# A change to a kernel

A Trainium2 kernel in raw Bass for eight cores. Each change is traced through the code before it is run; then its result is given, and at the end why.

## The inputs

From the reference program:

~~~python
D_MODEL = 1024
BATCH = 8
SEQ = 2048
DEPTH = 1
DEC_BATCH = 128
DEC_SEQ = 8
PAST_LEN = 16384
PAGE_SIZE = 128
MIX_WIDTH = D_MODEL
CONV_DIM = MIX_WIDTH // 2
CONV_GROUPS = 8
CONV_K = 3
HEADS_B = 8
HEAD_DIM_B = (MIX_WIDTH - CONV_DIM) // HEADS_B
CHUNK_DIM = HEADS_B * HEAD_DIM_B
CHUNK = 128
D_FF = ((8 * D_MODEL // 3 + 127) // 128) * 128
PLE_DIM = 256
IN_COLS = 3 * CONV_DIM + 2 * CHUNK_DIM
EPS = 1e-6
kernel_name = "hymba_conv_gmlp_macaron_step"
def setup_inputs(seed: int = 0) -> dict:
    key = jax.random.key(seed)
    ks = iter(jax.random.split(key, 40))
    f32 = jnp.float32
    def nrm(shape, scale):
        return jax.random.normal(next(ks), shape, f32) * scale
    def gain(shape):
        return 1.0 + 0.05 * jax.random.normal(next(ks), shape, f32)
    d = {}
    d["x_prompt"] = nrm((BATCH, SEQ, D_MODEL), 1.0)
    d["x_sample"] = nrm((DEC_BATCH, DEC_SEQ, D_MODEL), 1.0)
    d["p_prompt"] = nrm((DEPTH, BATCH, SEQ, PLE_DIM), 1.0)
    d["p_sample"] = nrm((DEPTH, DEC_BATCH, DEC_SEQ, PLE_DIM), 1.0)
    d["state_conv"] = nrm((DEPTH, DEC_BATCH, CONV_K - 1, CONV_DIM), 1.0)
    d["ffn1_pre_g"] = gain((DEPTH, D_MODEL))
    d["ffn1_post_g"] = gain((DEPTH, D_MODEL))
    d["ffn1_w_gate"] = nrm((DEPTH, D_MODEL, D_FF), D_MODEL ** -0.5)
    d["ffn1_w_up"] = nrm((DEPTH, D_MODEL, D_FF), D_MODEL ** -0.5)
    d["ffn1_w_down"] = nrm((DEPTH, D_FF, D_MODEL), D_FF ** -0.5)
    d["mix_pre_g"] = gain((DEPTH, D_MODEL))
    d["mix_post_g"] = gain((DEPTH, D_MODEL))
    d["w_in"] = nrm((DEPTH, D_MODEL, IN_COLS), D_MODEL ** -0.5)
    d["conv_w"] = nrm((DEPTH, CONV_K, CONV_DIM), CONV_K ** -0.5)
    d["v_norm_g"] = gain((DEPTH, HEADS_B, HEAD_DIM_B))
    d["w_s"] = nrm((DEPTH, HEADS_B, CHUNK, CHUNK), CHUNK ** -0.5)
    d["b_s"] = 1.0 + nrm((DEPTH, HEADS_B, CHUNK), 0.1)
    d["out_g_a"] = gain((DEPTH, CONV_DIM))
    d["out_g_b"] = gain((DEPTH, CHUNK_DIM))
    d["w_out"] = nrm((DEPTH, MIX_WIDTH, D_MODEL), MIX_WIDTH ** -0.5)
    d["ffn2_pre_g"] = gain((DEPTH, D_MODEL))
    d["ffn2_post_g"] = gain((DEPTH, D_MODEL))
    d["ffn2_w_gate"] = nrm((DEPTH, D_MODEL, D_FF), D_MODEL ** -0.5)
    d["ffn2_w_up"] = nrm((DEPTH, D_MODEL, D_FF), D_MODEL ** -0.5)
    d["ffn2_w_down"] = nrm((DEPTH, D_FF, D_MODEL), D_FF ** -0.5)
    d["ple_w_gate"] = nrm((DEPTH, D_MODEL, D_MODEL), D_MODEL ** -0.5)
    d["ple_w_proj"] = nrm((DEPTH, PLE_DIM, D_MODEL), PLE_DIM ** -0.5)
    d["ple_post_g"] = gain((DEPTH, D_MODEL))
    return d
~~~

## The kernel

This version passes the check below. Parts that the changes do not touch are left out, as marked.

~~~python
import numpy as np
import concourse.bass as bass
import concourse.mybir as mybir
from concourse.bass_utils import run_bass_kernel_spmd
F32 = mybir.dt.float32
BF16 = mybir.dt.bfloat16
AF = mybir.ActivationFunctionType
ALU = mybir.AluOpType
AX = mybir.AxisListType
NCORES = 8
D = 1024
FF = 2816
NFF = 22
SEQ = 2048
NSAMP = 128
NTOK = SEQ + NSAMP
WMAX = 1152
PLE = 256
EPS = 1e-6
NSLOT = 8
SLOT_EL = 4096
HALF = SLOT_EL // 2
NFILL = 44
# ... lines 24 to 27 left out
NGC = 32
F_GU = (0, 24)
F_DOWN = (11, 35)
# ... lines 31 to 36 stand in the diff
        self.known, self.at, self.n, self.step = known, {}, 0, step
    def up(self, *key):
        self.n += self.step
        self.at[key] = self.n
        return self.sem, self.step
    def done(self, *key):
        return self.sem, self.known[key] if self.known is not None else 1
    def all(self):
        return self.sem, self.known["all"] if self.known is not None else 1
class Pass:
    def __init__(self, idx, rows, tiles, sample):
# ... lines 48 to 53 stand in the diff
    def tile_of(self, b):
        return [ti for ti in range(self.nt) if b in self.blocks(ti)][0]
    def split(self, ti):
# ... lines 57 to 69 stand in the diff
]
D1, WO, D2 = range(3)
def turn_no(p, st, b):
    return (0, 27)[p] + st * PASSES[p].nb + b
def build_program(known):
    nc = bass.Bass("TRN2", target_bir_lowering=False)
    def din(name, shape):
        return nc.dram_tensor(name, list(shape), F32, kind="ExternalInput").ap()
    def dout(name, shape):
        return nc.dram_tensor(name, list(shape), F32, kind="ExternalOutput").ap()
    x_d = din("x", [NTOK, D])
    xT_d = din("xT", [128, 8 * NTOK])
    pT_d = din("pT", [128, 2, NTOK])
# ... lines 83 to 86 left out
    w_d = din("w", [NFILL, 128, SLOT_EL])
# ... lines 88 to 96 left out
    nT_t = nc.alloc_sbuf_tensor("nT", [128, 8, WMAX], BF16)
    big_t = nc.alloc_sbuf_tensor("big", [128, 2 * BIGF], BF16)
    ring_t = nc.alloc_sbuf_tensor("ring", [128, NSLOT, SLOT_EL], BF16)
    gain_t = nc.alloc_sbuf_tensor("gains", [128, 3, D], F32)
    zsc_t = nc.alloc_sbuf_tensor("zsc", [128, 2, D], F32)
    sg_t = nc.alloc_sbuf_tensor("sg", [128, 2, 512], F32)
    nbr_t = nc.alloc_sbuf_tensor("nbr", [128, 2, 8, 128], BF16)
# ... lines 104 to 108 left out
    st_t = nc.alloc_sbuf_tensor("st", [128, 16, 4], F32)
# ... lines 110 to 115 left out
    def tally(name, step=1):
        tallies[name] = t = Tally(nc, name, None if known is None else known[name], step)
        return t
    slot_in = [[tally("slot%d_%d" % (i, hf), 16) for hf in range(2)] for i in range(NSLOT)]
    gain_in = [tally("gain%d" % i, 16) for i in range(3)]
    turn_in = [tally("turn%d" % i, 16) for i in range(2)]
    h_in = [tally("h%d" % b, 16) for b in range(9)]
    xt_in = [[tally("xt%d_%d" % (i, c), 16) for c in range(2)] for i in range(3)]
# ... lines 124 to 126 left out
    pt_in = tally("pT", 16)
    small_out = tally("small", 16)
    vo_out = tally("vo", 16)
    y_out = [tally("y%d" % b, 16) for b in range(9)]
    pool_set = tally("pool_set")
    pe_xstat = tally("pe_xstat")
    pe_gu = tally("pe_gu")
    pe_tok = tally("pe_tok")
    pe_mix = tally("pe_mix")
    pe_stat = tally("pe_stat")
    pe_emb = tally("pe_emb")
# ... lines 138 to 144 left out
    dve_x = tally("dve_x")
    dve_gu = tally("dve_gu")
    dve_post = tally("dve_post")
    dve_pre = tally("dve_pre")
    dve_conv = tally("dve_conv")
    dve_mix = tally("dve_mix")
    dve_v = tally("dve_v")
# ... lines 152 to 157 stand in the diff
    def bank_ap(i):
        return ps[i // 2][:, 512 * (i % 2):512 * (i % 2) + 512]
    def bank_of(*key):
        return bank_ap(where(*key))
    def pair_of(*key):
        return ps[where(*key) // 2]
    bigf = big_t[:].bitcast(F32)
    hmid = big_t[:, 0:NFF * WMAX].rearrange("p (j s) -> p j s", j=NFF)
    ZR, YAB, MIXO = 0, 4608, 9216
    pT_v = bigf[:, 12672:12672 + 1152].bitcast(BF16).rearrange("p (k s) -> p k s", k=2)
# ... lines 168 to 189 left out
        return gain_t[:, i % 3, :]
    def gcol(i):
        return gc_t[:, i:i + 1]
# ... lines 193 to 199 stand in the diff
            return k8(bigf[:, 4096:6144].bitcast(BF16))
        return nT_t[:, :, c0:c0 + w]
    sg_flat = sg_t[:].rearrange("p a s -> p (a s)")
# ... lines 203 to 216 left out
    def h8(ap):
        return ap.rearrange("p (h d) -> p h d", h=8)
    def v_no(P, b):
# ... lines 220 to 232 stand in the diff
        free = [None] * 8
        def bank(key, freed):
            i = ring["n"] % 8
            ring["n"] += 1
            if free[i] is not None:
                pe.wait_ge(*free[i])
# ... lines 239 to 241 left out
        def pair(key, freed):
            i = (ring["n"] + 1) // 2 % 4
            ring["n"] = 2 * i + 2
            for j in (2 * i, 2 * i + 1):
                if free[j] is not None and (j % 2 == 0 or free[j] != free[j - 1]):
                    pe.wait_ge(*free[j])
            free[2 * i] = free[2 * i + 1] = freed
            place[key] = 2 * i
            return bank_ap(2 * i), bank_ap(2 * i + 1)
# ... lines 251 to 253 left out
        def x_stat(p, ti):
            c0, w = PASSES[p].tiles[ti]
            freed = act_x.done("ln", p, ti) if p == 1 and ti == 0 else dve_x.done("apply", p, ti, 7)
# ... lines 257 to 266 left out
        def gate_up(P, ffn):
            p = P.idx
            seen = set()
            for s, ti in P.gu_units(ffn):
                c0, w = P.tiles[ti]
                f = 44 * p + F_GU[ffn] + s
                for jj in range(2):
                    j = 2 * s + jj
                    wg = k8(slot(f)[:, 2048 * jj:2048 * jj + 1024])
# ... lines 276 to 282 stand in the diff
                    for k in range(8):
                        if ffn == 0 and ti not in seen:
                            pe.wait_ge(*dve_x.done("apply", p, ti, k))
                        ins = pe.matmul(out[:, 0:w], wg[:, k, :], nT_t[:, k, c0:c0 + w], start=(k == 0), stop=(k == 7))
                    seen.add(ti)
                    ins.then_inc(*pe_gu.up("g", p, ffn, j, ti))
                    out = bank(("u", p, ffn, j, ti), dve_gu.done(p, ffn, j, ti))
                    for k in range(8):
                        ins = pe.matmul(out[:, 0:w], wu[:, k, :], nT_t[:, k, c0:c0 + w], start=(k == 0), stop=(k == 7))
                    ins.then_inc(*pe_gu.up("u", p, ffn, j, ti))
                if p == 0 and ffn == 0 and (s, ti) == (2, 0):
                    x_stat(0, 2)
# ... lines 295 to 303 stand in the diff
                    for hf, out in enumerate(outs):
                        o = (k % 4) * 1024 + 512 * hf
                        ins = pe.matmul(out, lhs(k), slot(f0 + k // 4)[:, o:o + 512], start=(k == 0), stop=(k == nk - 1))
                    if k == nk - 1:
                        ins.then_inc(*pe_tok.up(*key))
                    elif k % 4 == 3:
                        ins.then_inc(*pe_tok.up("slot", f0 + k // 4))
                return
            for hf, out in enumerate(outs):
                for k in range(nk):
                    if first and hf == 0 and k % 4 == 0:
                        landed(f0 + k // 4)
                    o = (k % 4) * 1024 + 512 * hf
                    ins = pe.matmul(out, lhs(k), slot(f0 + k // 4)[:, o:o + 512], start=(k == 0), stop=(k == nk - 1))
# ... lines 318 to 329 stand in the diff
            out = bank((kind, p, ti, c), freed)
            if ti == 0 and c == 0:
                landed(44 * p + f)
# ... lines 333 to 336 left out
            ins.then_inc(*pe_mix.up(kind, p, ti, c))
# ... lines 338 to 388 left out
        def out_projection(P):
            p = P.idx
            for b in range(P.nb):
                outs = pair(("tok", p, WO, b), dve_post.done("scale", p, WO, b))
# ... lines 393 to 398 left out
        def gate(P, b, final):
            p = P.idx
            outs = pair(("gate", p, b), act_ple.done("sig", p, b))
# ... lines 402 to 404 left out
        def embed(P, b):
            p = P.idx
            outs = pair(("emb", p, b), dve_ple.done("prod half", 1, 7, 1) if (p, b) == (1, 7) else dve_ple.done("prod", p, b))
# ... lines 408 to 416 left out
        def gate_by_halves(P, b):
            p = P.idx
            outs = pair(("gate", p, b), act_ple.done("sig half", p, b, 1))
            pe.wait_ge(*turn_in[turn_no(p, D2, b) % 2].done(turn_no(p, D2, b)))
            for hf, out in enumerate(outs):
# ... lines 422 to 425 left out
                ins.then_inc(*pe_tok.up("gate half", p, b, hf))
        pe.wait_ge(*pool_set.done("ones"))
        warm_up(110)
        x_stat(0, 0)
        warm_up(70)
        x_stat(0, 1)
# ... lines 432 to 441 stand in the diff
                    for b in grp:
                        gate(P, b, b == 8)
                        if b == 3:
# ... lines 445 to 457 left out
    def act_program():
        act = nc.scalar
        def ladder(t, key, s, c, n):
            act.wait_ge(*t.done("sum", *key))
            act.activation(out=s[:, 1:2], in_=s[:, 0:1], func=AF.Ln, bias=c * EPS,
                           scale=c / n).then_inc(*t.up("ln", *key))
            act.wait_ge(*t.done("ln", *key))
            act.activation(out=s[:, 2:3], in_=s[:, 1:2], func=AF.Exp, scale=-0.5).then_inc(*t.up("rstd", *key))
        def x_square(p, ti):
            X = k8(XT[p, ti])
            sqt = x_sq_at(p, ti)
            for i in range(4):
# ... lines 470 to 473 left out
                elif i == 0:
                    act.wait_ge(*xt_in[ti][0].done(p))
                act.activation(out=sqt[:, 2 * i:2 * i + 2, :], in_=X[:, 2 * i:2 * i + 2, :],
                               func=AF.Square).then_inc(*act_x.up("sq", p, ti, i))
        def x_rstd(p, ti):
            w = PASSES[p].tiles[ti][1]
            src = bank_of("x", p, ti)[:, 0:w]
            dst = gain(NGAIN + GMPRE)[:, 0:512] if (p, ti) == (1, 0) else src
            act.wait_ge(*pe_xstat.done(p, ti))
            act.activation(out=dst, in_=src, func=AF.Ln, bias=EPS, scale=0.5).then_inc(*act_x.up("ln", p, ti))
            act.wait_ge(*act_x.done("ln", p, ti))
# ... lines 485 to 491 stand in the diff
                for jj in range(2):
                    j = 2 * s + jj
                    act.wait_ge(*pe_gu.done("g", p, ffn, j, ti))
                    if n % 2 in prior:
                        act.wait_ge(*dve_gu.done(*prior[n % 2]))
                    act.activation(out=sg_t[:, n % 2, 0:w], in_=bank_of("g", p, ffn, j, ti)[:, 0:w],
                                   func=AF.Silu).then_inc(*act_silu.up(p, ffn, j, ti))
# ... lines 499 to 505 left out
                    x_square(1, 1)
                if p == 1 and ffn == 0 and (s, ti) == (1, 0):
# ... lines 508 to 518 stand in the diff
            act.wait_ge(*pe_tok.done(p, st, b))
            act.activation(out=junk_of(b, j0), in_=k8(pair_of("tok", p, st, b)[:]), func=AF.Square,
                           accum_out=s[:, 0:1]).then_inc(*act_post.up("sum", p, st, b))
            ladder(act_post, (p, st, b), s, c, D)
        def pre(P, st, b):
            p = P.idx
            s = stat_pre[p, st, b]
            t = turn_no(p, st, b)
            act.wait_ge(*dve_post.done("h", p, st, b))
            if t >= 2:
                act.wait_ge(*turn_in[t % 2].done(t - 2))
            act.activation(out=nbr_t[:, t % 2, :, :], in_=h_t[:, b, :], func=AF.Square,
                           accum_out=s[:, 0:1]).then_inc(*act_pre.up("sum", p, st, b))
            ladder(act_pre, (p, st, b), s, 1.0, D)
        def stat_rstd(P, ti, half):
# ... lines 534 to 541 left out
            act.activation(out=dst, in_=bank_of("stat", p, ti, half)[:, 0:w], func=AF.Ln, bias=EPS,
                           scale=1.0).then_inc(*act_mix.up("ln", p, ti, half))
# ... lines 544 to 554 left out
        def mixer(P):
            p = P.idx
            for ti in range(P.nt):
# ... lines 558 to 568 left out
                for c in range(4):
                    act.wait_ge(*dve_conv.done("z", p, ti, c))
                    ins = act.activation(out=yab[:, c, c0:c0 + wp], in_=z[:, c, 2:2 + wp], func=AF.Copy,
                                         scale=gcol(CW + 8 + c))
# ... lines 573 to 640 left out
        def embedding_final(P):
# ... lines 642 to 654 left out
            for hf in range(2):
                cols = slice(512 * hf, 512 * hf + 512)
# ... lines 657 to 661 left out
            for hf in range(2):
                cols = slice(512 * hf, 512 * hf + 512)
# ... lines 664 to 666 left out
                if hf == 0:
                    act.wait_ge(*act_ple.done("sum half", p, 7, 0))
                    act.activation(out=q[:, 0:1], in_=q[:, 0:1], func=AF.Copy, bias=EPS,
                                   scale=1.0 / D).then_inc(*act_ple.up("mean half", p, 7))
            act.wait_ge(*act_ple.done("sum half", p, 7, 1))
            act.activation(out=q[:, 2:3], in_=q[:, 1:2], func=AF.Ln, bias=q[:, 0:1],
                           scale=1.0 / D).then_inc(*act_ple.up("ln", p, 7))
            act.wait_ge(*act_ple.done("ln", p, 7))
            act.activation(out=q[:, 3:4], in_=q[:, 2:3], func=AF.Exp, scale=-0.5).then_inc(*act_ple.up("rstd", p, 7))
        act.wait_ge(*pool_set.done("ones"))
        act.activation(out=st_t[:, 0, 0:1], in_=ones_t[:, 0:1], func=AF.Ln)
        for ti in range(2):
            x_square(0, ti)
            x_rstd(0, ti)
# ... lines 681 to 686 stand in the diff
            mixer(P)
            act.wait_ge(*vo_out.done(p))
            stat_rstd(P, P.nt - 1, 1)
            for b in range(P.nb):
                post(P, WO, b, 1.0, 0)
# ... lines 692 to 697 stand in the diff
                embedding_first(P)
            else:
                embedding_final(P)
# ... lines 701 to 703 left out
        for P in PASSES:
# ... lines 705 to 724 left out
    def zsc_owner(P, ti):
        b = P.nb - 1
        return b if b % 2 == ti % 2 else b - 1
    def dve_program():
# ... lines 729 to 731 left out
        def tt(out, in0, in1, op=ALU.mult):
            return dve.tensor_tensor(out=out, in0=in0, in1=in1, op=op)
        def x_apply(p, ti):
            c0, w = PASSES[p].tiles[ti]
            X = k8(XT[p, ti])
            r = gain(NGAIN + GMPRE)[:, 0:512] if (p, ti) == (1, 0) else bank_of("x", p, ti)
            dve.wait_ge(*act_x.done("rstd", p, ti))
            for k in range(8):
                stt(nT_t[:, k, c0:c0 + w], X[:, k, :], gcol(CG1 + k), r[:, 0:w]).then_inc(*dve_x.up("apply", p, ti, k))
        def rooms_free(j):
            for x in range(j * 576 // 1024, (j * 576 + 575) // 1024 + 1):
                if x < 4:
                    dve.wait_ge(*y_out[x].done(0, x))
                elif 8 <= x < 11:
# ... lines 746 to 756 stand in the diff
                        rooms_free(j)
# ... lines 758 to 776 stand in the diff
            s = stat_post[p, st, b]
            room = zsc_t[:, b % 2, :]
# ... lines 779 to 790 stand in the diff
            dve.wait_ge(*dve_post.done("scale", p, st, b))
            dve.wait_ge(*act_post.done("rstd", p, st, b))
            if st == D1:
                dve.wait_ge(*h_in[b].done(p, b))
            stt(h_t[:, b, :], room, s[:, 2:3], h_t[:, b, :], ALU.mult, ALU.add).then_inc(*dve_post.up("h", p, st, b))
        def pre(P, st, b):
            p = P.idx
            g = NGAIN * p + (GMPRE if st == D1 else G2PRE)
            t = turn_no(p, st, b)
            dve.wait_ge(*act_pre.done("rstd", p, st, b))
            if b == 0:
                dve.wait_ge(*gain_in[g % 3].done(g))
            stt(nbr_t[:, t % 2, :, :], k8(h_t[:, b, :]), stat_pre[p, st, b][:, 2:3],
                k8(gain(g))).then_inc(*dve_pre.up(p, st, b))
# ... lines 805 to 955 left out
        def embedding_final(P):
# ... lines 957 to 977 left out
            for hf, cols in enumerate(halves):
                dve.wait_ge(*dve_ple.done("zg half", p, 7, hf))
                ins = stt(gb_cols(7, cols), zg_of(7)[:, cols], stat_ple[p, 7][:, 3:4], h_t[:, 7, cols], ALU.mult, ALU.add)
                ins.then_inc(*dve_ple.up("y half", p, 7, hf))
        X = k8(XT[0, 0])
        for i in (1, 3):
            dve.wait_ge(*xt_in[0][i // 2].done(0))
            x2 = X[:, 2 * i:2 * i + 2, :]
            tt(x_sq_at(0, 0)[:, 2 * i:2 * i + 2, :], x2, x2).then_inc(*dve_x.up("sq", 0, 0, i))
        dve.wait_ge(*gcol_in.all())
        x_apply(0, 0)
# ... lines 989 to 994 stand in the diff
            mixer(P)
            norm_apply(P, P.nt - 1)
            for b in range(P.nb):
                post(P, WO, b, GMPOST)
# ... lines 999 to 1004 stand in the diff
            if P.idx == 0:
                embedding_first(P)
            else:
                embedding_final(P)
    def pool_program():
        pool = nc.gpsimd
        def freed(f):
            p, i = divmod(f, NFILL)
# ... lines 1013 to 1020 stand in the diff
                    pool.wait_ge(*pe_tok.done(p, (D1, D2)[ffn], nb - 1))
            if F_C <= i <= F_U and i != F_V:
# ... lines 1023 to 1049 stand in the diff
        set_up(pool.memset(ones_t[:], 1.0 / 512.0), "ones")
        set_up(pool.memset(mask_v, 1.0), "mask")
        set_up(pool.affine_select(out=mask_v, in_=mask_v, compare_op=ALU.is_ge, fill=0.0, base=0,
# ... lines 1053 to 1056 left out
        set_up(pool.affine_select(out=mbd3, in_=mbd3, compare_op=ALU.is_ge, fill=0.0, base=7,
                                  pattern=[[8, 16], [0, 8]], channel_multiplier=-1), "block high")
        set_up(pool.affine_select(out=mbd_v, in_=mbd_v, compare_op=ALU.is_ge, fill=0.0, base=0,
# ... lines 1060 to 1095 stand in the diff
            c0, w = PASSES[p].tiles[ti]
            o = 8 * (c0 if p == 0 else WMAX + c0)
            n = 8 * w // parts
            for i in range(parts):
                sp.dma_start(out=XT[p, ti][:, i * n:(i + 1) * n],
                             in_=xT_d[:, o + i * n:o + (i + 1) * n]).then_inc(*xt_in[ti][i].up(p))
        def x_load(p, b):
            r = PASSES[p].rows[b]
            sp.dma_start(out=h_t[:, b, :], in_=x_d[r:r + 128, :]).then_inc(*h_in[b].up(p, b))
# ... lines 1105 to 1107 left out
        def turn(p, st, b):
            t = turn_no(p, st, b)
            sp.wait_ge(*dve_pre.done(p, st, b))
            if t >= 1:
                sp.wait_ge(*turn_in[(t - 1) % 2].done(t - 1))
            sp.dma_start(out=nT_t[:, :, b * 128:(b + 1) * 128], in_=nbr_t[:, t % 2, :, :],
                         transpose=True).then_inc(*turn_in[t % 2].up(t))
        def store(P, b):
            r = P.rows[b]
            sp.wait_ge(*dve_ple.done("y", P.idx, b))
            sp.dma_start(out=y_d[r:r + 128, :], in_=gb(b)).then_inc(*y_out[b].up(P.idx, b))
# ... lines 1119 to 1128 stand in the diff
        for b in range(3):
            x_load(0, b)
        sp.dma_start(out=wst_v, in_=wsT_d).then_inc(*const_in.up("ws"))
        sp.dma_start(out=wss_v, in_=wsS_d).then_inc(*const_in.up("wss"))
        sp.dma_start(out=sct_t[:], in_=sc_d).then_inc(*const_in.up("sc"))
        for hf in range(2):
# ... lines 1135 to 1139 left out
        for P in PASSES:
# ... lines 1141 to 1209 left out
    def cols(v, n):
        return v.reshape(n, 128).T
# ... lines 1212 to 1274 left out
~~~

## The check

Each version is built for the chip and then run in the instruction-level simulator with its race detector on. The run must end, and the outputs must be finite and agree with the reference within bounds. A version can fail by a data race, a semaphore race, a deadlock, NaN or inf, wrong values, a read of memory that it has not written, or a refusal by the build. The simulator fills memory that was never written with NaN and refuses most reads of bytes that still belong to an earlier tile.

## Change 1, to the kernel above

~~~diff
--- before.py
+++ after.py
@@ -31,6 +31,13 @@
 F_C, F_H, F_V, F_B, F_U = 17, 18, 19, 20, 21
 F_OUT, F_GATE, F_EMB = 22, 41, 43
 ONE_HALF = (16, 40, 43)
+LAST_PAIR = NFF // 2 - 1
+SLOT = ([0, 1, 2, 3] * 2 + [0, 1, 2] + [3, 0, 1, 2, 4, 5] + [6, 7, 3, 0, 1, 2, 4]
+        + [5, 6, 7, 3] * 2 + [5, 6, 7] + [3, 5, 6, 7, 0, 1] + [2, 4, 1]
+        + [3, 5, 6, 7] * 2 + [3, 5, 6] + [7, 3, 5, 6, 2, 4] + [0, 1, 7, 3, 5, 6, 2]
+        + [4, 0, 1, 7] * 2 + [4, 0, 1] + [7, 4, 0, 1, 2, 3] + [5, 6, 3])
+WSUM = {(0, 0): (4, 5), (0, 1): (2, 4), (1, 0): (2, 4), (1, 1): (5, 6)}
+TSUM = {(0, 0): 6, (0, 1): 0, (1, 0): 0, (1, 1): 2}
 class Tally:
     def __init__(self, nc, name, known, step=1):
         self.sem = nc.alloc_semaphore(name)
@@ -48,6 +55,9 @@
         self.idx, self.rows, self.tiles, self.sample = idx, rows, tiles, sample
         self.nb, self.nt = len(rows), len(tiles)
         self.kept = len(rows) - 1
+        self.half = 64 * len(rows)
+        self.nsub = 2 if self.half > 512 else 1
+        self.sw = self.half // self.nsub
     def blocks(self, ti):
         c0, w = self.tiles[ti]
         return list(range(c0 // 128, (c0 + w) // 128))
@@ -57,13 +67,17 @@
         c0, w = self.tiles[ti]
         smp = self.sample is not None and self.sample in self.blocks(ti)
         return c0, w, (w - 128 if smp else w), smp
+    def heads(self, ffn):
+        return 2 if ffn else 3
     def gu_units(self, ffn):
-        heads = range(3)
         if self.idx == 0 and ffn == 0:
-            order = [(0, 0), (0, 1), (1, 0), (1, 1), (2, 0), (2, 1), (0, 2), (1, 2), (2, 2)]
-        else:
-            order = [(s, ti) for ti in range(self.nt) for s in heads]
-        return order + [(s, ti) for s in range(3, NFF // 2) for ti in range(self.nt)]
+            return [(0, 0), (0, 1), (1, 0), (1, 1), (2, 0), (2, 1), (0, 2), (1, 2), (2, 2)]
+        return [(s, ti) for ti in range(self.nt) for s in range(self.heads(ffn))]
+    def st_units(self, ffn):
+        return [(s, q) for s in range(self.heads(ffn), NFF // 2) for q in range(self.nsub)]
+    def cols(self, half, q):
+        o = half * self.half + q * self.sw
+        return slice(o, o + self.sw)
 PASSES = [
     Pass(0, [128 * b for b in range(8)] + [SEQ], [(0, 384), (384, 384), (768, 384)], 8),
     Pass(1, [1024 + 128 * b for b in range(8)], [(0, 512), (512, 512)], None),
@@ -152,6 +166,10 @@
     dve_norm = tally("dve_norm")
     dve_ple = tally("dve_ple")
     dve_const = tally("dve_const")
+    pe_st = tally("pe_st")
+    act_st = tally("act_st")
+    dve_st = tally("dve_st")
+    dve_sum = tally("dve_sum")
     place = {}
     def where(*key):
         return known["place"][key] if known is not None else 0
@@ -193,7 +211,34 @@
     def k8(ap):
         return ap.rearrange("p (k s) -> p k s", k=8)
     def slot(f):
-        return ring_t[:, f % NSLOT, :]
+        return ring_t[:, SLOT[f], HALF if f % NFILL == F_EMB else 0:]
+    def landings(f):
+        if f % NFILL == F_EMB:
+            return [slot_in[SLOT[f]][1]]
+        return slot_in[SLOT[f]][0:1 if f % NFILL in ONE_HALF else 2]
+    def halves_of(f):
+        v = slot(f).rearrange("p (j m h s) -> p m j h s", j=2, m=2, h=2)
+        return v[:, :, 0, 0, :], v[:, :, 1, 0, :], v[:, :, 0, 1, :], v[:, :, 1, 1, :]
+    def wsum(p, ffn, s, i):
+        r = ring_t[:, WSUM[p, ffn][s % 2], :]
+        return r[:, 1024 * (i - 1):1024 * i].rearrange("p (m s) -> p m s", m=2)
+    def tsum(P, ffn, i):
+        if i == 2:
+            return nT_t[:, 0:4, P.half:2 * P.half]
+        r = ring_t[:, TSUM[P.idx, ffn]:TSUM[P.idx, ffn] + 2, :].rearrange("p a s -> p (a s)")
+        o = {1: 0, 3: 1, 4: 2}[i] * 4 * P.half
+        return r[:, o:o + 4 * P.half].rearrange("p (k s) -> p k s", k=4)
+    nbr_f = nbr_t[:].rearrange("p a k s -> p (a k s)").bitcast(F32)
+    pT_f = bigf[:, 12672:12672 + 1152]
+    def partial(i, m, u, w):
+        if i == 1:
+            return zsc_t[:, 0, 512 * m:512 * m + w]
+        if i == 3:
+            return zsc_t[:, 1, 512 * m:512 * m + w]
+        return (nbr_f if u % 2 else pT_f)[:, 512 * m:512 * m + w]
+    CY, CZ, CX = 0, 4, 6
+    def st_bank(kind, m, u, n):
+        return CY + 2 * ((u + n) % 2) + m if kind == CY else kind + m
     def x_sq_at(p, ti):
         c0, w = PASSES[p].tiles[ti]
         if (p, ti) == (1, 0):
@@ -220,13 +265,6 @@
         return (0 if P.idx == 0 else 9) + b
     def sq_no(P, ti, half, c):
         return (0 if P.idx == 0 else 24) + 8 * ti + 4 * half + c
-    def silu_no(P, ffn):
-        n = 0
-        for p in PASSES:
-            for f in range(2):
-                if (p.idx, f) == (P.idx, ffn):
-                    return n
-                n += NFF * p.nt
     def pe_program():
         pe = nc.tensor
         ring = {"n": 0}
@@ -276,7 +314,7 @@
                     wu = k8(slot(f)[:, 2048 * jj + 1024:2048 * jj + 2048])
                     out = bank(("g", p, ffn, j, ti), act_silu.done(p, ffn, j, ti))
                     if ti == 0:
-                        pe.wait_ge(*slot_in[f % NSLOT][jj].done(f))
+                        pe.wait_ge(*landings(f)[jj].done(f))
                     if ffn == 1 and ti not in seen:
                         for b in P.blocks(ti):
                             pe.wait_ge(*turn_in[turn_no(p, WO, b) % 2].done(turn_no(p, WO, b)))
@@ -295,9 +333,64 @@
                 if p == 1 and ffn == 0 and (s, ti) == (1, 0):
                     x_stat(1, 1)
         def landed(f):
-            pe.wait_ge(*slot_in[f % NSLOT][0].done(f))
-            if f % NFILL not in ONE_HALF:
-                pe.wait_ge(*slot_in[f % NSLOT][1].done(f))
+            for t in landings(f):
+                pe.wait_ge(*t.done(f))
+        def seven_products(P, ffn):
+            p = P.idx
+            units = P.st_units(ffn)
+            n = len(units)
+            def part(u, i, m, bank, weight, k0, tokens, start):
+                s, q = units[u]
+                out = bank_ap(bank)[:, 0:P.sw]
+                for k in range(4):
+                    ins = pe.matmul(out, weight[:, m, 128 * k:128 * k + 128], tokens[:, k0 + k, :],
+                                    start=(start and k == 0), stop=(k == 3), skip_group_check=True)
+                ins.then_inc(*pe_st.up(p, ffn, s, q, i, m))
+            def finish(u):
+                s, q = units[u]
+                b = halves_of(44 * p + F_GU[ffn] + s)
+                for m in range(2):
+                    pe.wait_ge(*act_st.done(p, ffn, s, q, 3, m))
+                    part(u, 4, m, st_bank(CY, m, u, n), wsum(p, ffn, s, 4), 4, nT_t[:, :, P.cols(1, q)], False)
+                for m in range(2):
+                    pe.wait_ge(*dve_st.done(p, ffn, s, q, "c22", m))
+                    o = q * P.sw
+                    part(u, 3, m, st_bank(CZ, m, u, n), b[3], 0, tsum(P, ffn, 4)[:, :, o:o + P.sw], False)
+            def start_on(bank, freed):
+                if free[bank] is not None:
+                    pe.wait_ge(*free[bank])
+                free[bank] = freed
+                return bank
+            for u, (s, q) in enumerate(units):
+                f = 44 * p + F_GU[ffn] + s
+                b = halves_of(f)
+                lo, hi = P.cols(0, q), P.cols(1, q)
+                o = slice(q * P.sw, (q + 1) * P.sw)
+                if q == 0:
+                    landed(f)
+                for m in range(2):
+                    freed = act_st.done(p, ffn, s, q, "s21", 0) if m == 0 else dve_st.done(p, ffn, s, q, "h21", 0)
+                    part(u, 1, m, start_on(st_bank(CY, m, u, n), freed), b[0], 0, nT_t[:, :, lo], True)
+                if u:
+                    finish(u - 1)
+                for m in range(2):
+                    freed = dve_st.done(p, ffn, s, q, "c11", m)
+                    part(u, 2, m, start_on(st_bank(CX, m, u, n), freed), b[2], 4, nT_t[:, :, lo], True)
+                if u == 0:
+                    pe.wait_ge(*dve_sum.done("t", p, ffn, 4))
+                if q == 0:
+                    pe.wait_ge(*dve_sum.done("w", p, ffn, s, 4))
+                for m in range(2):
+                    pe.wait_ge(*act_st.done(p, ffn, s, q, 1, m))
+                    part(u, 6, m, st_bank(CY, m, u, n), wsum(p, ffn, s, 2), 0, tsum(P, ffn, 2)[:, :, o], False)
+                for m in range(2):
+                    freed = dve_st.done(p, ffn, s, q, "c12", m)
+                    part(u, 5, m, start_on(st_bank(CZ, m, u, n), freed), wsum(p, ffn, s, 1), 0, tsum(P, ffn, 1)[:, :, o], True)
+                for m in range(2):
+                    pe.wait_ge(*act_st.done(p, ffn, s, q, 2, m))
+                    part(u, 7, m, st_bank(CY, m, u, n), wsum(p, ffn, s, 3), 0, tsum(P, ffn, 3)[:, :, o], False)
+            finish(n - 1)
+            ring["n"] = 6
         def token_block(key, lhs, nk, f0, outs, first, final):
             if final:
                 for k in range(nk):
@@ -318,12 +411,27 @@
             ins.then_inc(*pe_tok.up(*key))
         def down(P, ffn):
             p, st = P.idx, (D1, D2)[ffn]
-            for b in range(P.nb):
-                outs = pair(("tok", p, st, b), dve_post.done("scale", p, st, b))
-                if b == P.blocks(P.tile_of(b))[0]:
-                    pe.wait_ge(*dve_gu.done(p, ffn, NFF - 1, P.tile_of(b)))
-                token_block((p, st, b), lambda k: hmid[:, k, b * 128:(b + 1) * 128], NFF, 44 * p + F_DOWN[ffn], outs,
-                            b == 0, b == P.nb - 1)
+            f0 = 44 * p + F_DOWN[ffn]
+            outs = {}
+            for i in range(6):
+                landed(f0 + i)
+                if i == 0:
+                    pe.wait_ge(*dve_st.done(p, ffn, LAST_PAIR - 2, P.nsub - 1, "h12", 0))
+                if i == 4:
+                    pe.wait_ge(*dve_st.done(p, ffn, LAST_PAIR, P.nsub - 1, "h12", 0))
+                for b in range(3):
+                    if i == 0:
+                        outs[b] = pair(("tok", p, st, b), dve_post.done("scale", p, st, b))
+                    for hf, out in enumerate(outs[b]):
+                        for k in range(4 * i, min(4 * i + 4, NFF)):
+                            o = (k % 4) * 1024 + 512 * hf
+                            ins = pe.matmul(out, hmid[:, k, b * 128:(b + 1) * 128], slot(f0 + i)[:, o:o + 512],
+                                            start=(k == 0), stop=(k == NFF - 1), skip_group_check=True)
+                    if i == 5:
+                        ins.then_inc(*pe_tok.up(p, st, b))
+            for b in range(3, P.nb):
+                out = pair(("tok", p, st, b), dve_post.done("scale", p, st, b))
+                token_block((p, st, b), lambda k: hmid[:, k, b * 128:(b + 1) * 128], NFF, f0, out, False, b == P.nb - 1)
         def project(P, kind, f, ti, c, freed):
             p = P.idx
             c0, w = P.tiles[ti]
@@ -432,10 +540,12 @@
         warm_up(16)
         for P in PASSES:
             gate_up(P, 0)
+            seven_products(P, 0)
             down(P, 0)
             mixer(P)
             out_projection(P)
             gate_up(P, 1)
+            seven_products(P, 1)
             down(P, 1)
             if P.idx == 0:
                 for grp in ((0, 1, 2), (3, 4, 5), (6, 7, 8)):
@@ -485,7 +595,7 @@
             act.activation(out=dst, in_=dst, func=AF.Exp, scale=-0.5).then_inc(*act_x.up("rstd", p, ti))
         def gate_up(P, ffn):
             p = P.idx
-            n = silu_no(P, ffn)
+            n = 0
             prior = {}
             for s, ti in P.gu_units(ffn):
                 w = P.tiles[ti][1]
@@ -508,11 +618,48 @@
                     x_rstd(1, 1)
                 if ffn == 1 and (s, ti) == (0, 0):
                     pre(P, WO, P.nb - 1)
-        stat = {"n": 0}
-        def next_stat():
-            s = st_t[:, stat["n"] % 16, :]
-            stat["n"] += 1
-            return s
+        def seven_products(P, ffn):
+            p, w = P.idx, P.sw
+            units = P.st_units(ffn)
+            n = len(units)
+            def take(u, i, src, m):
+                s, q = units[u]
+                act.wait_ge(*pe_st.done(p, ffn, s, q, src, m))
+                if u >= (2 if i == 2 else 1):
+                    act.wait_ge(*dve_st.done(p, ffn, *units[u - (2 if i == 2 else 1)], {1: "h11", 2: "h12", 3: "h22"}[i], 0))
+                act.activation(out=partial(i, m, u, w), in_=bank_ap(st_bank(CY, m, u, n))[:, 0:w],
+                               func=AF.Copy).then_inc(*act_st.up(p, ffn, s, q, i, m))
+            def silu_sum(u, i, c):
+                s, q = units[u]
+                act.wait_ge(*dve_st.done(p, ffn, s, q, "c" + c, 0))
+                act.activation(out=partial(i, 0, u, w), in_=partial(i, 0, u, w),
+                               func=AF.Silu).then_inc(*act_st.up(p, ffn, s, q, "s" + c, 0))
+            def silu_bank(u):
+                s, q = units[u]
+                act.wait_ge(*pe_st.done(p, ffn, s, q, 4, 0))
+                if u >= 2:
+                    act.wait_ge(*dve_st.done(p, ffn, *units[u - 2], "h21", 0))
+                else:
+                    act.wait_ge(*dve_gu.done(p, ffn, 2 * P.heads(ffn) - 1, P.nt - 1))
+                act.activation(out=sg_t[:, u % 2, 0:w], in_=bank_ap(st_bank(CY, 0, u, n))[:, 0:w],
+                               func=AF.Silu).then_inc(*act_st.up(p, ffn, s, q, "s21", 0))
+            if (p, ffn) == (1, 0):
+                for b in (4, 5):
+                    act.wait_ge(*y_out[b].done(0, b))
+            for u in range(n + 1):
+                if u < n:
+                    for m in range(2):
+                        take(u, 1, 1, m)
+                if u:
+                    silu_sum(u - 1, 3, "22")
+                    silu_bank(u - 1)
+                    silu_sum(u - 1, 2, "12")
+                if u < n:
+                    for m in range(2):
+                        take(u, 2, 6, m)
+                    silu_sum(u, 1, "11")
+                    for m in range(2):
+                        take(u, 3, 7, m)
         def post(P, st, b, c, j0):
             p = P.idx
             s = stat_post[p, st, b]
@@ -681,6 +828,7 @@
         for P in PASSES:
             p = P.idx
             gate_up(P, 0)
+            seven_products(P, 0)
             for b in range(P.nb):
                 post(P, D1, b, 4.0, 14)
                 pre(P, D1, b)
@@ -692,6 +840,7 @@
                 if b >= 1:
                     pre(P, WO, b - 1)
             gate_up(P, 1)
+            seven_products(P, 1)
             for b in range(P.nb):
                 post(P, D2, b, 4.0, 0)
             if p == 0:
@@ -746,11 +895,19 @@
                     dve.wait_ge(*y_out[x - 2].done(0, x - 2))
         def gate_up(P, ffn):
             p = P.idx
-            n = silu_no(P, ffn)
+            n = 0
             for s, ti in P.gu_units(ffn):
                 c0, w = P.tiles[ti]
+                if (s, ti) == (1, P.nt - 1):
+                    token_sum(P, ffn, 1)
+                    token_sum(P, ffn, 3)
+                    for i in (1, 3, 2, 4):
+                        weight_sum(P, ffn, P.heads(ffn), i)
                 for jj in range(2):
                     j = 2 * s + jj
+                    if (s, ti, jj) == (P.heads(ffn) - 1, P.nt - 1, 1):
+                        token_sum(P, ffn, 2)
+                        token_sum(P, ffn, 4)
                     dve.wait_ge(*act_silu.done(p, ffn, j, ti))
                     dve.wait_ge(*pe_gu.done("u", p, ffn, j, ti))
                     if p == 1 and ffn == 0 and ti == 0:
@@ -758,19 +915,108 @@
                     tt(hmid[:, j, c0:c0 + w], bank_of("u", p, ffn, j, ti)[:, 0:w],
                        sg_t[:, n % 2, 0:w]).then_inc(*dve_gu.up(p, ffn, j, ti))
                     n += 1
-                    if p == 0 and ffn == 0 and (s, ti, jj) == (8, 0, 0):
+                if p == 0 and ffn == 0 and (s, ti) == (2, 0):
+                    x_apply(0, 2)
+                if p == 1 and ffn == 0 and (s, ti) == (1, 0):
+                    x_apply(1, 1)
+                if ffn == 1 and (s, ti) == (0, 0):
+                    pre(P, WO, P.nb - 1)
+        def token_sum(P, ffn, i):
+            p, h = P.idx, P.half
+            a11, a12 = nT_t[:, 0:4, 0:h], nT_t[:, 4:8, 0:h]
+            a21, a22 = nT_t[:, 0:4, h:2 * h], nT_t[:, 4:8, h:2 * h]
+            t = [None] + [tsum(P, ffn, k) for k in (1, 2, 3, 4)]
+            if i == 1:
+                if ffn == 0:
+                    dve.wait_ge(*dve_x.done("apply", p, P.nt - 1, 7))
+                else:
+                    for b in range(P.nb):
+                        dve.wait_ge(*turn_in[turn_no(p, WO, b) % 2].done(turn_no(p, WO, b)))
+                    dve.wait_ge(*pe_tok.done(p, WO, P.nb - 1))
+                if (p, ffn) == (1, 0):
+                    dve.wait_ge(*pe_emb.done(0, 8))
+                tt(t[1], a21, a22, ALU.add).then_inc(*dve_sum.up("t", p, ffn, 1))
+            if i == 3:
+                tt(t[3], a11, a21, ALU.subtract).then_inc(*dve_sum.up("t", p, ffn, 3))
+            if i == 2:
+                dve.wait_ge(*dve_sum.done("t", p, ffn, 3))
+                dve.wait_ge(*pe_gu.done("u", p, ffn, 2 * P.heads(ffn) - 1, P.nt - 1))
+                tt(t[2], t[1], a11, ALU.subtract).then_inc(*dve_sum.up("t", p, ffn, 2))
+            if i == 4:
+                dve.wait_ge(*dve_sum.done("t", p, ffn, 2))
+                tt(t[4], a12, t[2], ALU.subtract).then_inc(*dve_sum.up("t", p, ffn, 4))
+        def weight_sum(P, ffn, s, i):
+            p = P.idx
+            f = 44 * p + F_GU[ffn] + s
+            b11, b12, b21, b22 = halves_of(f)
+            t = [None] + [wsum(p, ffn, s, k) for k in (1, 2, 3, 4)]
+            if i == 1:
+                for land in landings(f):
+                    dve.wait_ge(*land.done(f))
+                if s - 2 >= P.heads(ffn):
+                    dve.wait_ge(*pe_st.done(p, ffn, s - 2, P.nsub - 1, 4, 1))
+                tt(t[1], b12, b11, ALU.subtract).then_inc(*dve_sum.up("w", p, ffn, s, 1))
+            if i == 3:
+                tt(t[3], b22, b12, ALU.subtract).then_inc(*dve_sum.up("w", p, ffn, s, 3))
+            if i == 2:
+                dve.wait_ge(*dve_sum.done("w", p, ffn, s, 1))
+                tt(t[2], b22, t[1], ALU.subtract).then_inc(*dve_sum.up("w", p, ffn, s, 2))
+            if i == 4:
+                dve.wait_ge(*dve_sum.done("w", p, ffn, s, 2))
+                tt(t[4], b21, t[2], ALU.subtract).then_inc(*dve_sum.up("w", p, ffn, s, 4))
+        def seven_products(P, ffn):
+            p, w = P.idx, P.sw
+            units = P.st_units(ffn)
+            n = len(units)
+            def total(u, i, src, kind, c, m):
+                s, q = units[u]
+                dve.wait_ge(*act_st.done(p, ffn, s, q, i, m))
+                dve.wait_ge(*pe_st.done(p, ffn, s, q, src, m))
+                tt(partial(i, m, u, w), bank_ap(st_bank(kind, m, u, n))[:, 0:w], partial(i, m, u, w),
+                   ALU.add).then_inc(*dve_st.up(p, ffn, s, q, "c" + c, m))
+            def hidden(u, i, c):
+                s, q = units[u]
+                half, j = int(c[0]) - 1, 2 * s + int(c[1]) - 1
+                dve.wait_ge(*act_st.done(p, ffn, s, q, "s" + c, 0))
+                if c == "21":
+                    dve.wait_ge(*pe_st.done(p, ffn, s, q, 4, 1))
+                    a, b = bank_ap(st_bank(CY, 1, u, n))[:, 0:w], sg_t[:, u % 2, 0:w]
+                else:
+                    dve.wait_ge(*dve_st.done(p, ffn, s, q, "c" + c, 1))
+                    a, b = partial(i, 1, u, w), partial(i, 0, u, w)
+                tt(hmid[:, j, P.cols(half, q)], a, b).then_inc(*dve_st.up(p, ffn, s, q, "h" + c, 0))
+            for u in range(n + 1):
+                if u:
+                    for m in range(2):
+                        total(u - 1, 3, 5, CZ, "22", m)
+                    if p == 1 and ffn == 0:
+                        rooms_free(2 * units[u - 1][0])
+                        rooms_free(2 * units[u - 1][0] + 1)
+                    hidden(u - 1, 3, "22")
+                    hidden(u - 1, 0, "21")
+                    for m in range(2):
+                        total(u - 1, 2, 3, CZ, "12", m)
+                if u < n:
+                    s, q = units[u]
+                    if s < LAST_PAIR and q == 0:
+                        weight_sum(P, ffn, s + 1, 1)
+                        weight_sum(P, ffn, s + 1, 3)
+                    if (p, ffn, s, q) == (0, 0, 8, 0):
                         dve.wait_ge(*pool_set.done("masks"))
                         dve.wait_ge(*const_in.all())
                         tt(wmT_t[:], wst_v, mask_v.unsqueeze(1).broadcast_to([128, 8, 128]))
                         tt(wmTs_t[:].rearrange("p h (q t) -> p h q t", q=16),
                            wss_v.unsqueeze(2).broadcast_to([128, 8, 16, 8]),
                            mbd3.unsqueeze(1).broadcast_to([128, 8, 16, 8])).then_inc(*dve_const.up("wms"))
-                if p == 0 and ffn == 0 and (s, ti) == (2, 0):
-                    x_apply(0, 2)
-                if p == 1 and ffn == 0 and (s, ti) == (1, 0):
-                    x_apply(1, 1)
-                if ffn == 1 and (s, ti) == (0, 0):
-                    pre(P, WO, P.nb - 1)
+                    for m in range(2):
+                        total(u, 1, 2, CX, "11", m)
+                if u:
+                    hidden(u - 1, 2, "12")
+                if u < n:
+                    if s < LAST_PAIR and q == P.nsub - 1:
+                        weight_sum(P, ffn, s + 1, 2)
+                        weight_sum(P, ffn, s + 1, 4)
+                    hidden(u, 1, "11")
         def post(P, st, b, gi):
             p = P.idx
             g = NGAIN * p + gi
@@ -779,12 +1025,10 @@
             dve.wait_ge(*act_post.done("sum", p, st, b))
             if b == 0:
                 dve.wait_ge(*gain_in[g % 3].done(g))
-            if st == D1 and p == 1 and b < 2:
-                dve.wait_ge(*y_out[4 + b].done(0, 4 + b))
+            if st in (D1, D2) and b < 2:
+                dve.wait_ge(*dve_st.done(p, (0, None, 1)[st], LAST_PAIR, P.nsub - 1, "h12", 0))
             if st == WO and b < 2:
                 dve.wait_ge(*dve_norm.done(p, max(ti for ti in range(P.nt) if ti % 2 == b)))
-            if st == D2 and b < 2:
-                dve.wait_ge(*dve_post.done("h", p, WO, zsc_owner(P, b)))
             if b >= 2:
                 dve.wait_ge(*dve_post.done("h", p, st, b - 2))
             tt(room, pair_of("tok", p, st, b)[:], gain(g)).then_inc(*dve_post.up("scale", p, st, b))
@@ -989,6 +1233,7 @@
         x_apply(0, 1)
         for P in PASSES:
             gate_up(P, 0)
+            seven_products(P, 0)
             for b in range(P.nb):
                 post(P, D1, b, G1POST)
                 pre(P, D1, b)
@@ -999,6 +1244,7 @@
                 if b >= 1:
                     pre(P, WO, b - 1)
             gate_up(P, 1)
+            seven_products(P, 1)
             for b in range(P.nb):
                 post(P, D2, b, G2POST)
                 cast(P, b)
@@ -1013,8 +1259,11 @@
             P = PASSES[p]
             nt, nb = P.nt, P.nb
             for ffn in range(2):
-                if F_GU[ffn] <= i < F_GU[ffn] + 11:
-                    pool.wait_ge(*pe_gu.done("u", p, ffn, 2 * (i - F_GU[ffn]) + 1, nt - 1))
+                s = i - F_GU[ffn]
+                if 0 <= s < P.heads(ffn):
+                    pool.wait_ge(*pe_gu.done("u", p, ffn, 2 * s + 1, nt - 1))
+                if P.heads(ffn) <= s <= LAST_PAIR:
+                    pool.wait_ge(*pe_st.done(p, ffn, s, P.nsub - 1, 3, 1))
                 if F_DOWN[ffn] <= i < F_DOWN[ffn] + 5:
                     pool.wait_ge(*pe_tok.done("slot", f))
                 if i == F_DOWN[ffn] + 5:
@@ -1023,27 +1272,20 @@
                 pool.wait_ge(*pe_mix.done({F_C: "c", F_H: "h", F_B: "b", F_U: "u"}[i], p, nt - 1, 3))
             if i == F_V:
                 pool.wait_ge(*pe_mix.done("v", p, nb - 1))
-            if i in (F_OUT, F_GATE):
-                pool.wait_ge(*pe_tok.done("slot", f))
-            if i == F_OUT + 1:
-                pool.wait_ge(*pe_tok.done(p, WO, nb - 1))
-            if i == F_GATE + 1:
-                pool.wait_ge(*pe_tok.done("gate", p, nb - 1))
-            if i == F_EMB:
-                pool.wait_ge(*pe_emb.done(p, nb - 1))
-        def landed(f):
-            pool.wait_ge(*slot_in[f % NSLOT][0].done(f))
-            if f % NFILL not in ONE_HALF:
-                pool.wait_ge(*slot_in[f % NSLOT][1].done(f))
-        def fill(f):
-            if f >= NSLOT:
-                freed(f - NSLOT)
+        def sums_done(p, ffn):
+            pool.wait_ge(*pe_st.done(p, ffn, LAST_PAIR, PASSES[p].nsub - 1, 3, 1))
+        def fill(f, prior=None):
+            if prior is not None:
+                freed(prior)
             if f >= 3:
-                landed(f - 3)
-            for hf in range(1 if f % NFILL in ONE_HALF else 2):
+                for t in landings(f - 3):
+                    pool.wait_ge(*t.done(f - 3))
+            for hf, t in enumerate(landings(f)):
                 o = HALF * hf
-                pool.dma_start(out=slot(f)[:, o:o + HALF],
-                               in_=w_d[f % NFILL, :, o:o + HALF]).then_inc(*slot_in[f % NSLOT][hf].up(f))
+                pool.dma_start(out=slot(f)[:, o:o + HALF], in_=w_d[f % NFILL, :, o:o + HALF]).then_inc(*t.up(f))
+        def turned(p, st):
+            t = turn_no(p, st, PASSES[p].nb - 1)
+            pool.wait_ge(*turn_in[t % 2].done(t))
         def set_up(ins, key):
             ins.then_inc(*pool_set.up(key))
             pool.wait_ge(*pool_set.done(key))
@@ -1060,36 +1302,48 @@
                                   pattern=[[1, 128]], channel_multiplier=-1), "masks")
         set_up(pool.memset(carry_t[:], 0.0), "carry")
         pool.wait_ge(*xt_in[0][1].done(0))
-        for f in range(19):
+        for f in range(4):
             fill(f)
         for P in PASSES:
             p = P.idx
             f0 = 44 * p
-            if p == 1:
-                for f in range(52, 63):
-                    fill(f)
-            t = turn_no(p, D1, P.nb - 1)
-            pool.wait_ge(*turn_in[t % 2].done(t))
-            for f in range(f0 + 19, f0 + 28):
-                fill(f)
-            pool.wait_ge(*vo_out.done(p))
-            pool.wait_ge(*dve_pre.done(p, WO, P.nb - 1))
-            for i, r0 in enumerate((0, SEQ) if p == 0 else (1024,)):
-                n = 128 if i else 1024
-                pool.dma_start(out=pT_v[:, :, i * 1024:i * 1024 + n],
-                               in_=pT_d[:, :, r0:r0 + n]).then_inc(*pt_in.up(p, i))
-            t = turn_no(p, WO, P.nb - 1)
-            pool.wait_ge(*turn_in[t % 2].done(t))
-            for f in range(f0 + 28, f0 + 44):
-                fill(f)
-            if p == 0:
-                t = turn_no(p, D2, P.nb - 1)
-                pool.wait_ge(*turn_in[t % 2].done(t))
-                for f in range(44, 47):
-                    fill(f)
-                pool.wait_ge(*xt_in[1][0].done(1))
-                for f in range(47, 52):
-                    fill(f)
+            for ffn in range(2):
+                g0, d0 = f0 + F_GU[ffn], f0 + F_DOWN[ffn]
+                if (p, ffn) == (1, 0):
+                    turned(0, D2)
+                    for i in range(3):
+                        fill(g0 + i, F_DOWN[1] + i)
+                    pool.wait_ge(*xt_in[1][0].done(1))
+                    fill(g0 + 3, F_DOWN[1] + 3)
+                if ffn == 1:
+                    turned(p, WO)
+                for i in range(4, 11):
+                    fill(g0 + i, g0 + i - 4)
+                for i in range(4):
+                    fill(d0 + i, g0 + 7 + i)
+                sums_done(p, ffn)
+                fill(d0 + 4)
+                fill(d0 + 5)
+                if ffn == 0:
+                    fill(f0 + F_C)
+                    fill(f0 + F_H)
+                    turned(p, D1)
+                    for i in range(5):
+                        fill(f0 + F_V + i, d0 + i)
+                    g0 = f0 + F_GU[1]
+                    fill(g0, d0 + 5)
+                    fill(g0 + 1, f0 + F_C)
+                    fill(g0 + 2, f0 + F_H)
+                    fill(g0 + 3, f0 + F_V)
+                    continue
+                for i in range(2):
+                    fill(f0 + F_GATE + i)
+                fill(f0 + F_EMB)
+                pool.wait_ge(*dve_st.done(p, 1, LAST_PAIR, P.nsub - 1, "h12", 0))
+                for i, r0 in enumerate((0, SEQ) if p == 0 else (1024,)):
+                    n = 128 if i else 1024
+                    pool.dma_start(out=pT_v[:, :, i * 1024:i * 1024 + n],
+                                   in_=pT_d[:, :, r0:r0 + n]).then_inc(*pt_in.up(p, i))
     def sp_program():
         sp = nc.sync
         def xt_load(p, ti, parts=1):
@@ -1119,10 +1373,10 @@
         xt_load(0, 0, 2)
         sp.dma_start(out=gc_t[:], in_=gcol_d).then_inc(*gcol_in.up("gc"))
         xt_load(0, 1)
-        sp.wait_ge(*slot_in[0][1].done(0))
+        sp.wait_ge(*landings(0)[1].done(0))
         xt_load(0, 2)
-        for hf in range(2):
-            sp.wait_ge(*slot_in[3][hf].done(3))
+        for t in landings(3):
+            sp.wait_ge(*t.done(3))
         sp.wait_ge(*dve_x.done("apply", 0, 2, 7))
         gain_load(0)
         gain_load(1)
~~~

### Trace

1. Hunks in order.
- `SLOT`, `WSUM`, `TSUM`, `LAST_PAIR`: an explicit ring slot per fill, with other slots holding operand sums.
- `Pass` gains `half`, `nsub`, `sw`; `gu_units` keeps only head pairs, and `st_units` takes the rest.
- New tallies are `pe_st`, `act_st`, `dve_st`, `dve_sum`.
- Helpers place partials in `zsc_t`, `nbr_t` and the pT area, with banks CY 0-3, CZ 4-5, CX 6-7.
- PE, ACT and DVE each gain `seven_products`; `down` interleaves three blocks by weight slot.
- DVE gains `token_sum` and `weight_sum`; `rooms_free` calls move; `post` waits change.
- The pool fill order and its release waits are rewritten; SP waits use `landings`.

2. Sizes. Pass 0 has 9 blocks: `half` 576, `nsub` 2, `sw` 288. Pass 1 has 8: 512, 1, 512. With ffn 0 the heads are pairs 0-2, so units are s=3..10: n=16 in pass 0 and n=8 in pass 1. A partial needs columns up to 512+512=1024. `nbr_f` has 2·8·128/2=1024 and `pT_f` has 1152. A matmul output of 512 fp32 fills exactly one bank.

3. Does `SLOT` agree with the releases? Fills 0-10 use 0,1,2,3 cyclically; 11-16 use 3,0,1,2,4,5; 17-23 use 6,7,3,0,1,2,4; 24-34 cycle 5,6,7,3. `fill(g0 + i, g0 + i - 4)` always names the previous owner. `fill(f0 + F_V + i, d0 + i)` gives 19 on 11, both slot 3. Fill 24 follows 16, slot 5; 27 follows 19, slot 3. In pass 1, 44 follows 35, slot 3, and 47 follows 38, slot 7. Fill 43 takes the second half of slot 1, while 40 is in `ONE_HALF`. The table agrees.

4. Are the sum slots empty when written? Pass 0, ffn 1 uses 2,4 and 0,1: their owners 22, 23, 20, 21 finish before `pe_tok.done(p, WO, P.nb - 1)`, which `token_sum` waits for. Pass 1, ffn 0 uses the same slots after 39-43, closed by `pe_emb.done(0, 8)`. Pass 1, ffn 1 uses 5,6 and 2,3, whose owners 65, 66, 67, 64 precede the WO wait. Refills of sum slots follow `sums_done`.

5. Is the algebra right? S1=A21+A22, S3=A11-A21, S2=S1-A11, S4=A12-S2; T1=B12-B11, T3=B22-B12, T2=B22-T1, T4=B21-T2. Bank CY accumulates A11·B11, then S2·T2, then S3·T3, then A22·T4, giving C21 with the matching sign. The taken copies are P2, U2 and U3; adding A12·B21, then S1·T1 and S4·B22, gives C11, C22 and C12. Correct.

6. PSUM. At n=8, u=0 uses CY 0-1 and u=1 uses 2-3. Part 6 waits for `act_st` 1, part 7 for 2, part 4 for 3, so ACT reads and PE writes alternate. Only part 1 has `start`, so each bank's bits stay set, as the Trainium skill's PSUM page requires for accumulation. CZ restarts at part 5 after `c12` of the preceding unit. `start_on` waits for the last readers `s21`/`h21` in CY and `c11` in CX. After `ring["n"] = 6` the pairs are 6-7, 0-1, 2-3, each with `free` entries.

7. Can the three queues stall? At u, ACT takes 1(u), then needs `c22`(u-1), which DVE does first in its iteration; then `pe_st` 4(u-1), issued in `finish(u - 1)` after part 1(u); then `c12`(u-1). PE's part 6(u) needs weight sums, made in DVE iteration u-1 or in `gate_up`. Part 5(u) needs `c12`(u-1). DVE's `c11`(u) needs part 2(u), which precedes part 6. `weight_sum(s+1)` needs part 4 of s-1, already in `finish`. No cycle is visible.

8. In-place T2 over A21 in `nT_t`: `token_sum(…, 2)` waits for `pe_gu.done("u", p, ffn, 2 * P.heads(ffn) - 1, P.nt - 1)`, the last gate/up reader. It sits before the last DVE product, which PE does not need for that matmul. PE's reads wait for `dve_sum` "t" 4.

9. Partial storage. zsc in pass 1 ffn 0: ACT waits for `y_out[4]` and `y_out[5]` of pass 0. pT area: overwritten after `pe_emb.done(0, 8)` via part 6; reloaded after `h12` of the last pair. zsc in ffn 1: ACT's `pre` waits for `h` of WO. These hold.

10. Now the pass-0 output rooms inside `hmid`. `rooms_free(j)` converts j to 1024-word rooms: x<4 waits for `y_out[x]`, and 8≤x<11 for `y_out[x-2]`. So room 8, fp32 words 8192-9215, is read by the store of pass-0 block 6, and room 9 by block 7. Before, each j was checked before its write. Now, which write of unit u comes first? `hidden(u, 1, "11")` at the end of iteration u. But `rooms_free(2 * units[u - 1][0])` covers a unit only in iteration u+1, before `h22`.

11. Run pass 1, ffn 0. Unit 0, s=3, writes j=6, words 3456 to 3711, room 3; head j=5 spans 2880-3455 and already waited for room 3. Harmless.
Unit 4, s=7: `h11` writes `hmid[:, 14, 0:512]`, words 8064 to 8319, so 8192-8319 are in room 8. DVE's checks so far end at `rooms_free(13)`, words 7488-8063, room 7. The wait for `y_out[6]` comes in iteration 5 through `rooms_free(14)`, after this write.
Unit 5, s=8: j=16 begins at word 9216, room 9. Iteration 5 checked j=14,15, ending at 9215. `y_out[7]` is waited for only in iteration 6.
Unit 6, j=18 begins at 10368, room 10; j=17 reaches 10367 and was checked in iteration 6, before it.

12. Does another chain order those stores? ACT waits for `y_out` 4 and 5 only, separate semaphores. `pe_emb.done(0, 8)` says nothing about a store. SP issuing later DMAs after the stores is no completion: the Trainium skill's DMA page says completion is not FIFO per issuing engine. The pool waits on `xt_in`, turns and slots. SP's later waits are left out; no printed line waits for `y_out[6]` or `y_out[7]` earlier.

13. Late consumers: `down` waits for `h12` of pair 8 before k 0-15 and of pair 10 before k 16-21, so hmid reads are covered. `post` guards zsc with the last `h12`.

14. Weighing: slots, banks, queue order and algebra close. The `h11` writes of j=14 and j=16 in pass 1 precede the waits for the output stores that read those bytes. The stores probably finish early, so the values would survive, but nothing printed orders them; a race detector should report that. The remaining doubt is an unseen SP wait. Forecast: a data race.

Verdict before the run: it fails with a data race (chance of passing: 19 in 100).

### Result

The version failed with a data race.

~~~text
RaceCondition: Single-core race (core 0)
WRITE(big) without proper synchronization with prior op READ(big) that updates y6 to 16, but this WRITE only waited on y6 >= 0. The prior op is SDMA packets on HWDGE queue of SP (qSPDynamicHW) engines 0,1,2,3,4,5,6,7,8,9,10,11,12,13,14,15 (#65 on engine 0).
Prior Instruction I-14732 :  SP DMACopy out=[dt.float32@y_set+786432:[[1024, 128], [1, 1024]]] in=[dt.float32@big_set+8192:[[13824, 128], [1, 1024]]] queue=qSPDynamicHW mode=Copy oob_is_err=True cce_op=AluOpType.bypass single_packet=False ant_dge_precooked=True  update:S[y6]+=16
Current Instruction I-13181 : DVE TensorTensor out=[dt.bfloat16@big_set+16128:[[27648, 128], [1, 512]]] in=[dt.float32@zsc_set+512:[[2048, 128], [1, 512]], dt.float32@zsc_set:[[2048, 128], [1, 512]]] op=AluOpType.mult  update:S[dve_st]++1
~~~

## Trying a fix

Step 11 found it: DVE's write at 16128 is 14·1152, `h11` of pair 7 in unit 4; SP's read at 8192 is room 8, storing block 6 (`y6`). Even rows need their `rooms_free` before `h11`, which also mends row 16 against `y7`; odd rows keep theirs before `h22`.

~~~diff
--- before.py
+++ after.py
@@ -991,5 +991,4 @@
                         total(u - 1, 3, 5, CZ, "22", m)
                     if p == 1 and ffn == 0:
-                        rooms_free(2 * units[u - 1][0])
                         rooms_free(2 * units[u - 1][0] + 1)
                     hidden(u - 1, 3, "22")
@@ -1017,4 +1016,6 @@
                         weight_sum(P, ffn, s + 1, 2)
                         weight_sum(P, ffn, s + 1, 4)
+                    if p == 1 and ffn == 0:
+                        rooms_free(2 * s)
                     hidden(u, 1, "11")
         def post(P, st, b, gi):
~~~

Row `2 * s` is now checked before its first write and row `2 * s + 1` before its own, on the same queue. The waits name pass-0 stores, which should depend on nothing in these pass-1 units, so a deadlock is unlikely. No memory or semaphore is added. The remaining risk is a later fault in pass 1, in the second set of sums, the refills or the final embedding, which the stop in unit 4 hid. Chance of passing: 77 in 100.

The patched version passed the check.

The patched version was not run on a chip. The patch cures the fault. It gives up no part of the change: even rows wait sooner for their stores, and odd rows wait where they did. The run does not show that row 16 would have raced against `y_out[7]` without its moved call, since no run tested that alone. That a deadlock was unlikely rested partly on left-out SP lines, and none occurred.

## Why change 1 failed

The deciding rule is on the Trainium skill's DMA page: a DMA's completion semaphore shows that the transfer is over, and issue order does not. Before the change, `gate_up` wrote every row of `hmid` and called `rooms_free(j)` at `ti == 0`, directly before the row's first write. After it, `h11` writes row `2 * s` in iteration u, and that row's guard ran only in iteration u + 1.

A chip has the same missing order and could store overwritten rows of `y`; whether the timing ever allows it was not tested.

The trace in hindsight. Steps 10 and 11 decided it, and their numbers hold.

Step 3's slot table recounts true. Three smaller statements are off, and none bears on the fault. In step 5 the first taken copy, `take(u, 1, 1, m)`, is of part 1, A11·B11, so the label "P2" does not match the part number; the sums that follow are right. In step 6 "Only part 1 has `start`" holds for the CY banks alone, since parts 2 and 5 also pass `True`, on CX and CZ. In step 8 "T2" is the token sum that step 5 calls S2.

Step 12 rested on left-out SP lines; the result settles that doubt for `y_out[6]`. The second place in step 11, j=16 against `y_out[7]`, is not in the message; the patched version's `rooms_free(2 * s)` covers it too. Steps 4, 7 and 9 are supported by the pass of the patched version.

To carry over. When a change splits one guarded write per row into several writes at different points of a software pipeline, put the guard ahead of the earliest write, and map its element range onto the old buffer to see which store still reads there.
